# Modulated attention, MLP and long-convolution layers over 256 tokens

A Trainium2 kernel in raw Bass, and a series of changes to it. Each change is traced through the code, then its result is given.

The kernel runs an attention layer and a long-convolution layer, each with an MLP and modulated norms and gates, on 256 tokens of width 2048 held in `x`. Weights arrive through `sp_iter` as units in the four-slot ring `raw`; `act_split` copies a unit to `w_hi`, `dve_split` puts the remainder in `w_lo`, and `pe_iter` multiplies both by split activations into pairs of `ps` banks that the readout classes drain. Alongside, slabs of `mod_w` land in `slab`, the Vector engine scales them by `silu` and accumulates them in `acc`, and the Tensor engine sums `acc` over partitions to give `mod`. The engines run separate streams. Counting semaphores such as `hi_ready`, `split_ready`, `units_done`, `psum_free`, `slab_landed` and `slabs_used` order them, with thresholds computed from the iteration T, the unit n or the slab round.

## The inputs

The reference program's inputs, by name, type and shape:

~~~text
x: float32 [1, 256, 2048]
c: float32 [1, 2048]
ctx: float32 [1, 256, 2048]
c_ctx: float32 [2048]
mod_w: float32 [2, 2048, 12288]
mod_b: float32 [2, 12288]
norm_mix_g: float32 [2, 2048]
norm_mlp_g: float32 [2, 2048]
attn_w_in: float32 [1, 2048, 3072]
attn_w_out: float32 [1, 2048, 2048]
attn_sink: float32 [1, 8]
attn_q_norm: float32 [1, 128]
attn_k_norm: float32 [1, 128]
hy_w_in: float32 [1, 2048, 6144]
hy_b_in: float32 [1, 6144]
hy_conv_w: float32 [1, 3, 6144]
hy_conv_b: float32 [1, 6144]
hy_f_w1: float32 [1, 33, 64]
hy_f_b1: float32 [1, 64]
hy_f_freq1: float32 [1, 64]
hy_f_w2: float32 [1, 64, 64]
hy_f_b2: float32 [1, 64]
hy_f_freq2: float32 [1, 64]
hy_f_w3: float32 [1, 64, 4096]
hy_skip: float32 [1, 2, 2048]
hy_w_out: float32 [1, 2048, 2048]
hy_b_out: float32 [1, 2048]
mlp_w1: float32 [2, 2048, 8192]
mlp_w2: float32 [2, 8192, 2048]
final_g: float32 [2048]
~~~

## The kernel

This version passes the check below. Parts that the changes do not touch are left out, as marked.

~~~python
import math
from contextlib import ExitStack
import numpy as np
import concourse.bass as bass
from concourse import mybir
P = 128
D = 2048
TOK = 256
KB = D // P
D_FF = 4 * D
GRID_W = 64
HEAD = 128
THETA = 10000.0
WINDOW = 128
EPS = 1e-6
QSCALE = HEAD ** -0.5
HEADS = 16
A_HEADS = 8
KV_HEADS = 4
KV_COL = HEADS * HEAD
FILTER_EMB = 33
HID = 64
TARGET = 1e-2
MAX_DECAY = math.log(TARGET) / 0.3
MIN_DECAY = math.log(TARGET) / 1.5
NFREQ = 256
N_MOD = 6
UNIT_KB = 4
UNIT_COLS = 256
SLAB = 1024
RING = 4
PE_SLABS = (1, 4, 7, 10, 12, 14)
START_RING = 8
MAGIC = 1.5 * 2.0 ** 23
F32 = mybir.dt.float32
F32R = mybir.dt.float32r
ACT = mybir.ActivationFunctionType
ALU = mybir.AluOpType
AX = mybir.AxisListType
ds = bass.ds
VECS = {}
# ... lines 42 to 47 left out
N_VECS = _at
IDENT, SWAP, N_CONST = 0, P, 2 * P
COS, SIN, MASK, N_ROPE = 0, TOK, 2 * TOK, 2 * TOK + KV_HEADS * 2 * P
NO_SINK = -1e30
# ... lines 52 to 87 left out
def build(nc, a):
    stack = ExitStack()
    def sem(name):
        return stack.enter_context(nc.semaphore(name))
    def sb(name, shape, dt=F32, scope=None):
        return (scope or stack).enter_context(nc.sbuf_tensor(name, shape, dt))
    with stack:
        x = sb("x", [P, KB, TOK])
        vecs = sb("vecs", [P, N_VECS])
        const = sb("const", [P, N_CONST])
        mod = sb("mod", [P, 2 * N_MOD * KB])
        mod_ctx = sb("mod_ctx", [P, 2 * KB])
        silu = sb("silu", [P, 2 * KB])
        silu_e = sb("silu_e", [P, 2 * KB])
        gain = sb("gain", [P, 2 * KB])
        gate_bias = sb("gate_bias", [P, KB])
        ones = sb("ones", [P, P])
        neg_sink = sb("neg_sink", [P, HEADS])
        sm = sb("sm", [P, 2, 4])
        rs_a, rs_r = sb("rs_a", [P, 32]), sb("rs_r", [P, 32])
        rs_y, rs_t = sb("rs_y", [P, 32]), sb("rs_t", [P, 32])
        tap_sums = sb("tap_sums", [P, 2 * KB])
        rs_k, rs_q = sb("rs_k", [P, 8]), sb("rs_q", [P, 2 * HEADS])
        rs_filter = sb("rs_filter", [P, 32])
        raw = sb("raw", [P, RING, UNIT_KB, UNIT_COLS])
        w_hi = sb("w_hi", [P, RING, UNIT_KB, UNIT_COLS], F32R)
        w_lo = sb("w_lo", [P, RING, UNIT_KB, UNIT_COLS], F32R)
# ... lines 115 to 118 left out
        with ExitStack() as early:
            s = early
            hid_a, hid_k, hid_1 = (sb(n, [HID, TOK], scope=s) for n in ("hid_a", "hid_k", "hid_1"))
            hid_2 = sb("hid_2", [HID, TOK], scope=s)
            f_w = sb("f_w", [HID, 2 * HID + 4], scope=s)
            feats = sb("feats", [FILTER_EMB, TOK], scope=s)
            w3 = sb("w3", [HID, 2, 2, 512], scope=s)
            decay = sb("decay", [P, 2, 2, 512], scope=s)
            taps = sb("taps", [P, 2, 2, 512], scope=s)
            spec = sb("spec", [P, 4, 512], scope=s)
            acc_odd = sb("acc_odd", [P, 2, SLAB], scope=s)
            rows = sb("rows", [2, SLAB], scope=s)
            sum_sq = sb("sum_sq", [P, 4, 2 * TOK], scope=s)
            fwd0 = sb("fwd0", [P, 2, 2 * NFREQ], scope=s)
        with ExitStack() as mid:
            s = mid
            probs = sb("probs", [P, 4, 512], scope=s)
            probs_t = sb("probs_t", [P, 2, 4, TOK], scope=s)
            k_sq = probs_t[:, 0]
# ... lines 138 to 154 left out
            vt = sb("vt", [P, KV_HEADS, 2 * TOK], scope=s)
        with ExitStack() as s:
            u = sb("u", [P, 3, 4, TOK], scope=s)
            z_tok = sb("z_tok", [P, 2, 2, 256], scope=s)
            h_spec = sb("h_spec", [P, 4, 512], scope=s)
            y_spec = sb("y_spec", [P, 2, 4, 256], scope=s)
            fwd = sb("fwd", [P, 2, 2 * NFREQ], scope=s)
            back = sb("back", [P, 4, TOK], scope=s)
        ps = stack.enter_context(nc.psum_tensor("ps", [P, 8, 512], F32))
        ps_all = ps[:].rearrange("p b n -> p (b n)")
        spec_dram = nc.dram_tensor("spec_dram", (8, P, 4, 512), F32, kind="Internal").ap()
        ident = const[:, IDENT:IDENT + P]
        swap = const[:, SWAP:SWAP + P]
        cos, sin = rope[:, COS:COS + TOK], rope[:, SIN:SIN + TOK]
        mask = rope[:, MASK:N_ROPE].rearrange("p (h b k) -> p h b k", h=KV_HEADS, b=2)
        def vec(name, i=0, n=1):
            return vecs[:, ds(VECS[name] + i, n)]
        in_const, in_vecs, in_x, in_ctx = sem("in_const"), sem("in_vecs"), sem("in_x"), sem("in_ctx")
        in_fw, in_feats, in_fwd0 = sem("in_fw"), sem("in_feats"), sem("in_fwd0")
        in_rope = sem("in_rope")
        in_fwd, in_back = sem("in_fwd"), sem("in_back")
        in_w3 = [sem("in_w3_0"), sem("in_w3_1")]
        in_decay = [sem("in_decay_0"), sem("in_decay_1")]
        unit_landed = [sem(f"unit_landed{j}") for j in range(RING)]
        slab_landed = [sem(f"slab_landed{j}") for j in range(RING)]
        hi_ready, split_ready = sem("hi_ready"), sem("split_ready")
        units_done = sem("units_done")
        lo_copied, psum_free = sem("lo_copied"), sem("psum_free")
        slabs_used, acc_ready = sem("slabs_used"), sem("acc_ready")
        start_landed = [sem(f"start_landed{j}") for j in range(START_RING)]
        start_free = [sem(f"start_free{j}") for j in range(START_RING)]
        rows_copied, start_turned, start_summed = sem("rows_copied"), sem("start_turned"), sem("start_summed")
        sq_summed, stat_summed = sem("sq_summed"), sem("stat_summed")
        mod_cols, mod_ready = sem("mod_cols"), sem("mod_ready")
        started = sem("started")
        silu_exp, silu_v = sem("silu_exp"), sem("silu_v")
        squares, square_sums = sem("squares"), sem("square_sums")
        rs_v, rs_root = sem("rs_v"), sem("rs_root")
        gains, normed, norm_hi, norm_ready = sem("gains"), sem("normed"), sem("norm_hi"), sem("norm_ready")
        x_hi_added = sem("x_hi_added")
        squared, hidden_hi, hidden_ready = sem("squared"), sem("hidden_hi"), sem("hidden_ready")
        centred, tapped = sem("centred"), sem("tapped")
        hid_mm, hid_v, hid_sin = sem("hid_mm"), sem("hid_v"), sem("hid_sin")
# ... lines 198 to 213 left out
        stored = [sem(f"stored{c}") for c in range(4)]
        T_Q, T_KV, T_OUT, T_MLP0 = 1, 5, 7, 11
        T_HY = T_MLP0 + 32
        T_HOUT = T_HY + 12
        T_MLP1 = T_HOUT + 4
        M_Q = 0
        M_KV, M_ATT = M_Q + 4, M_Q + 12
        M_OUT = M_ATT + 8
        M_MLP0 = M_OUT + 4
        M_HY = M_MLP0 + 36
        M_HOUT = M_HY + 16
        M_END = M_HOUT + 4
        FIN_Q, FIN_KV, FIN_ATT, FIN_OUT, FIN_MLP0 = 1, 2, 3, 4, 5
        FIN_HY = FIN_MLP0 + 8
        FIN_HOUT = FIN_HY + 4
        half = SLAB // P
        class Slabs:
            def __init__(self, layer, halves, per, m4, first_kb=0):
                self.layer, self.halves, self.per, self.m4, self.kb0 = layer, halves, per, m4, first_kb
            def each(self, i, j0, n):
                nh = len(self.halves)
                for j in range(j0, j0 + n):
                    kb = self.kb0 + i * (self.per // nh) + j // nh
                    first = isinstance(kb, int) and kb == 0
                    yield j % RING, self.m4 + i * (self.per // RING) + j // RING, kb, j % nh, self.halves[j % nh], first
        def sp_slabs(e, sl, i, j0, n):
            for slot, m4, kb, _, h, _ in sl.each(i, j0, n):
                e.wait_ge(slabs_used, 4 * m4 + slot + 1)
                e.dma_start(slab[:, slot, :], a["mod_w"][sl.layer, ds(kb * P, P), ds(h * SLAB, SLAB)]
                            ).then_inc(slab_landed[slot], 16)
        def sp_iter(e, T, w, row, col, i, sl):
            for n in range(8):
                e.wait_ge(split_ready, 8 * T + n - 3)
                src = w[ds(row + (n % 4) * UNIT_KB * P, UNIT_KB * P), ds(col + (n // 4) * UNIT_COLS, UNIT_COLS)]
                e.dma_start(raw[:, n % RING], src.rearrange("(k p) n -> p k n", p=P)
                            ).then_inc(unit_landed[n % RING], 16)
                if sl and n >= 4:
                    r = sl.per // 4
                    sp_slabs(e, sl, i, (n - 4) * r, r)
        def start_slot(j):
            j %= START_RING
            return slab[:, j] if j < RING else raw[:, j - RING].rearrange("p k n -> p (k n)")
        def sp_call(e, T, n, w, row, col, sl):
            with e.Fori(0, n) as i:
                sp_iter(e, T + i, w, row, col + i * 512, i, sl)
        def pe_iter(e, T, tile, ready, ctx_tile=None, stats=None, before=None):
            for n in range(8):
                if before:
                    before(n)
                if stats is not None and n == 7:
                    pe_stats(e, *stats)
                g = n // 4
                e.wait_ge(hi_ready, 8 * T + n + 1)
                if ready:
                    e.wait_ge(*ready(n % 4))
                if n % 4 == 0:
                    e.wait_ge(psum_free, 2 * T + g - 1)
                for kk in range(UNIT_KB):
                    kb = (n % 4) * UNIT_KB + kk
                    for fb in range(2):
                        for t, bank in ((tile, 2 * g + fb), (ctx_tile, 4 + 2 * g + fb)):
                            if t is not None:
                                e.matmul(ps[:, bank, :], w_hi[:, n % RING, kk, fb * P:(fb + 1) * P], t[:, kb, :],
                                         start=(kb == 0), stop=False)
                e.wait_ge(split_ready, 8 * T + n + 1)
                for kk in range(UNIT_KB):
                    kb = (n % 4) * UNIT_KB + kk
                    for fb in range(2):
                        for t, bank in ((tile, 2 * g + fb), (ctx_tile, 4 + 2 * g + fb)):
                            if t is not None:
                                mm = e.matmul(ps[:, bank, 0:TOK], w_lo[:, n % RING, kk, fb * P:(fb + 1) * P],
                                              t[:, kb, 0:TOK], start=False, stop=(kb == KB - 1))
                mm.then_inc(units_done, 1)
        def pe_call(e, T, n, tile, ready, k=None):
            pe_iter(e, T, tile, ready(0))
            with e.Fori(1, n) as i:
                pe_iter(e, T + i, tile, ready(i), None, None if k is None else (k, i - 1))
        def pe_finish(e, sl_count, fin, n_acc):
            e.wait_ge(slabs_used, 4 * sl_count + 4)
            e.wait_ge(mod_ready, fin + 1)
            for h in range(n_acc):
                for b in range(half):
                    at = h * half + b
                    mm = e.matmul(ps[:, 4, at:at + 1], acc[:, h, b * P:(b + 1) * P], ones[:, 0:1],
                                  start=True, stop=True)
            mm.then_inc(mod_cols, 1)
        def act_split(e, T, n):
            e.wait_ge(unit_landed[n % RING], 16 * (2 * T + n // 4 - 1))
            e.wait_ge(units_done, 8 * T + n - 3)
            e.activation(w_hi[:, n % RING], raw[:, n % RING], ACT.Copy).then_inc(hi_ready, 1)
        def dve_split(e, T, n):
            e.wait_ge(hi_ready, 8 * T + n + 1)
            e.tensor_tensor(w_lo[:, n % RING], raw[:, n % RING], w_hi[:, n % RING].bitcast(F32),
                            ALU.subtract).then_inc(split_ready, 1)
        def dve_slabs(e, sl, i, j0, n):
            for slot, m4, kb, ac, _, first in sl.each(i, j0, n):
                e.wait_ge(slab_landed[slot], 16 * (m4 + 1))
                scale = silu[:, ds(kb, 1)]
                if first:
                    e.tensor_scalar(acc[:, ac], slab[:, slot], scale, None, ALU.mult).then_inc(slabs_used, 1)
                else:
                    e.wait_ge(slabs_used, 4 * m4 + slot + 5 - len(sl.halves))
                    e.scalar_tensor_tensor(acc[:, ac], slab[:, slot], scale, acc[:, ac],
                                           ALU.mult, ALU.add).then_inc(slabs_used, 1)
        def dve_finish(e, fin, dests):
            e.wait_ge(mod_cols, fin + 1)
            for h, at in enumerate(dests):
                ins = e.tensor_tensor(mod[:, ds(at, half)], ps[:, 4, h * half:(h + 1) * half], vec("mod_b", at, half),
                                      ALU.add)
            ins.then_inc(mod_ready, 1)
            e.wait_ge(mod_ready, fin + 2)
        class Readout:
            def bank(self, g, part):
                return ps[:, 2 * g:2 * g + 2, part * TOK:(part + 1) * TOK]
            def act_wait(self, e, T, g):
                e.wait_ge(units_done, 8 * T + 4 * g + 4)
                e.wait_ge(psum_free, 2 * T + g - 1)
            def act_head(self, e, T, g):
                self.act_wait(e, T, g)
                e.activation(lo_sum[:, g], self.bank(g, 1), ACT.Copy).then_inc(lo_copied, 1)
            def act_tail(self, e, T, g):
                pass
            def dve_tail(self, e, T, g):
                pass
        class Queries(Readout):
            def __init__(self, i):
                self.i = i
            def act_head(self, e, T, g):
                self.act_wait(e, T, g)
                e.activation(lo_sum[:, g], self.bank(g, 1), ACT.Copy, scale=QSCALE).then_inc(lo_copied, 1)
            def dve_head(self, e, T, g):
                e.wait_ge(lo_copied, 2 * T + g + 1)
                e.scalar_tensor_tensor(q[:, ds(4 * self.i + 2 * g, 2), :], self.bank(g, 0), QSCALE, lo_sum[:, g],
                                       ALU.mult, ALU.add).then_inc(psum_free, 1)
        class KeysValues(Readout):
            def __init__(self, dst):
                self.dst = dst
            def ctx_bank(self, g, part):
                return ps[:, 4 + 2 * g:6 + 2 * g, part * TOK:(part + 1) * TOK]
            def act_head(self, e, T, g):
                self.act_wait(e, T, g)
                e.activation(lo_sum[:, g], self.bank(g, 1), ACT.Copy)
                e.activation(sum_sb[:, g], self.ctx_bank(g, 1), ACT.Copy).then_inc(lo_copied, 1)
            def dve_head(self, e, T, g):
                e.wait_ge(lo_copied, 2 * T + g + 1)
                d = self.dst[:, 2 * g:2 * g + 2, :]
                e.tensor_tensor(d[:, :, 0:TOK], self.bank(g, 0), lo_sum[:, g], ALU.add)
                e.tensor_tensor(d[:, :, TOK:2 * TOK], self.ctx_bank(g, 0), sum_sb[:, g],
                                ALU.add).then_inc(psum_free, 1)
        class Gated(Readout):
            def __init__(self, gate, i, n_out, bias=None):
                self.gate, self.i, self.n_out, self.bias = gate, i, n_out, bias
                self.ready = {G1: FIN_KV, G2: FIN_MLP0, G3: FIN_HY - 1, G4: FIN_HOUT}[gate] + 2
            def act_head(self, e, T, g):
                self.act_wait(e, T, g)
                e.wait_ge(mod_ready, self.ready)
                for fb in range(2):
                    f = 4 * self.i + 2 * g + fb
                    bias = gate_bias[:, ds(f, 1)] if self.bias else 0.0
                    ins = e.activation(lo_sum[:, g, fb], ps[:, 2 * g + fb, TOK:2 * TOK], ACT.Identity,
                                       bias=bias, scale=mod[:, ds(self.gate + f, 1)])
                ins.then_inc(lo_copied, 1)
            def dve_head(self, e, T, g):
                e.wait_ge(lo_copied, 2 * T + g + 1)
                for fb in range(2):
                    f = 4 * self.i + 2 * g + fb
                    xf = x[:, ds(f, 1), :]
                    ins = e.scalar_tensor_tensor(xf, ps[:, 2 * g + fb:2 * g + fb + 1, 0:TOK],
                                                 mod[:, ds(self.gate + f, 1)], xf, ALU.mult, ALU.add)
                ins.then_inc(x_hi_added, 1)
                e.wait_ge(x_hi_added, self.n_out + 2 * self.i + g + 1)
                xg = x[:, ds(4 * self.i + 2 * g, 2), :]
                e.tensor_tensor(xg, xg, lo_sum[:, g], ALU.add).then_inc(psum_free, 1)
        class Hidden(Readout):
            def __init__(self, i, n_hid):
                self.i, self.n = i, n_hid
            def dve_head(self, e, T, g):
                e.wait_ge(lo_copied, 2 * T + g + 1)
                e.tensor_tensor(sum_sb[:, g], self.bank(g, 0), lo_sum[:, g], ALU.add).then_inc(psum_free, 1)
                e.wait_ge(psum_free, 2 * T + g + 1)
                e.scalar_tensor_tensor(sum_sb[:, g], sum_sb[:, g], 0.0, sum_sb[:, g],
                                       ALU.max, ALU.mult).then_inc(squared, 1)
            def act_tail(self, e, T, g):
                e.wait_ge(squared, self.n + 2 * self.i + g + 1)
                e.activation(alt[:, ds(4 * self.i + 2 * g, 2), 0:TOK], sum_sb[:, g], ACT.Copy).then_inc(hidden_hi, 1)
            def dve_tail(self, e, T, g):
                e.wait_ge(hidden_hi, self.n + 2 * self.i + g + 1)
                f = ds(4 * self.i + 2 * g, 2)
                e.tensor_tensor(alt[:, f, TOK:2 * TOK], sum_sb[:, g], alt[:, f, 0:TOK].bitcast(F32),
                                ALU.subtract).then_inc(hidden_ready, 1)
        class ShortConv(Readout):
            def __init__(self, part, col, n):
                self.part, self.col, self.n = part, col, n
            def act_head(self, e, T, g):
                self.act_wait(e, T, g)
                for fb in range(2):
                    ins = e.activation(lo_sum[:, g, fb], ps[:, 2 * g + fb, TOK:2 * TOK], ACT.Identity,
                                       bias=vec("b_in", self.col + 2 * g + fb))
                ins.then_inc(lo_copied, 1)
            def dve_head(self, e, T, g):
                e.wait_ge(lo_copied, 2 * T + g + 1)
                e.tensor_tensor(sum_sb[:, g], self.bank(g, 0), lo_sum[:, g], ALU.add).then_inc(psum_free, 1)
# ... lines 416 to 452 left out
        def act_flush(e, T, r):
            r.act_tail(e, T, 0)
            r.act_head(e, T, 1)
            r.act_tail(e, T, 1)
# ... lines 457 to 483 left out
        def dve_flush(e, T, r):
            r.dve_tail(e, T, 0)
            r.dve_head(e, T, 1)
            r.dve_tail(e, T, 1)
        def act_call(e, T, n, prev, kind, norm=None, k=None):
            with_ctx = norm is not None and norm[0] == 0
            act_iter(e, T, prev, kind(0), norm, 0 if with_ctx else None)
            with e.Fori(1, n) as i:
                act_iter(e, T + i, kind(i - 1), kind(i), None, i if with_ctx else None,
                         None if k is None else (k, i - 1))
            return kind(n - 1)
        def dve_call(e, T, n, prev, kind, sl, finish=None, norm=None):
            with_ctx = norm is not None and norm[0] == 0
            dve_iter(e, T, prev, kind(0), 0, sl, finish, norm, 0 if with_ctx else None)
            with e.Fori(1, n) as i:
                dve_iter(e, T + i, kind(i - 1), kind(i), i, sl, None, None, i if with_ctx else None)
            return kind(n - 1)
        def act_stats(e, k, c, T):
            e.wait_ge(psum_free, 2 * T + 2)
            e.wait_ge(square_sums, 4 * k + c)
            e.activation(sq[:, 0], x[:, ds(4 * c, 4), :], ACT.Square).then_inc(squares, 1)
        def pe_stats(e, k, c):
            e.wait_ge(squares, 4 * k + c + 1)
            for kk in range(4):
                mm = e.matmul(ps_all[:, ds(6 * 512 + TOK * c, TOK)], ones[:], sq[:, 0, kk, :],
                              start=(kk == 0), stop=(kk == 3))
            mm.then_inc(square_sums, 1)
# ... lines 511 to 517 left out
        def dve_rsqrt(e, r, sums, n, scale, eps, out, *waits, temps=(rs_a, rs_r, rs_y, rs_t)):
            for w in waits:
                e.wait_ge(*w)
            A, R, Y, Tm = (t[:, 0:n] for t in temps)
            e.tensor_scalar(A, sums, scale, eps, ALU.mult, ALU.add).then_inc(rs_v, 1)
            e.wait_ge(rs_v, 6 * r + 1)
            e.reciprocal(R, A).then_inc(rs_v, 1)
            e.wait_ge(rs_root, r + 1)
            e.tensor_tensor(Tm, Y, Y, ALU.mult).then_inc(rs_v, 1)
            e.wait_ge(rs_v, 6 * r + 3)
            e.tensor_tensor(Tm, Tm, A, ALU.mult).then_inc(rs_v, 1)
            e.wait_ge(rs_v, 6 * r + 4)
            e.tensor_scalar(Tm, Tm, -0.5, 1.5, ALU.mult, ALU.add).then_inc(rs_v, 1)
            e.wait_ge(rs_v, 6 * r + 5)
            e.tensor_tensor(out, Y, Tm, ALU.mult).then_inc(rs_v, 1)
            e.wait_ge(rs_v, 6 * r + 6)
        def act_root(e, r, n, temps=(rs_a, rs_r, rs_y, rs_t)):
            e.wait_ge(rs_v, 6 * r + 2)
            e.activation(temps[2][:, 0:n], temps[1][:, 0:n], ACT.Sqrt).then_inc(rs_root, 1)
        def factors(k):
            at = TOK * (k == 1)
            return rs_tok[:, at:at + TOK].rearrange("p (a t) -> p a t", a=1).to_broadcast([P, 4, TOK])
        def norm_part(k, c):
            return hm[:, 0 if k == 1 else c % 2]
# ... lines 542 to 558 left out
        def dve_norm_lo(e, k, dst, c):
            e.wait_ge(norm_hi, 4 * k + c + 1)
            e.tensor_tensor(dst[:, ds(4 * c, 4), TOK:2 * TOK], norm_part(k, c),
                            dst[:, ds(4 * c, 4), 0:TOK].bitcast(F32), ALU.subtract).then_inc(norm_ready, 1)
        def act_norm_hi(e, k, dst, c):
            e.wait_ge(normed, 8 * k + 2 * c + 2)
            e.activation(dst[:, ds(4 * c, 4), 0:TOK], norm_part(k, c), ACT.Copy).then_inc(norm_hi, 1)
        def dve_gain(e, n, dst, scale_cols, g):
            e.scalar_tensor_tensor(dst, scale_cols, 1.0, g, ALU.add, ALU.mult).then_inc(gains, 1)
            e.wait_ge(gains, n)
        def mods(layer, s_):
            return mod[:, (layer * N_MOD + s_) * KB:(layer * N_MOD + s_ + 1) * KB]
        NORM_X = (0, x, gain[:, 0:KB], mods(0, 0), lat)
        NORM_CTX = (1, xc, gain[:, KB:2 * KB], mod_ctx[:, 0:KB], alt)
        NORM_MLP = ((2, x, gain[:, 0:KB], mods(0, 3), lat), (4, x, gain[:, 0:KB], mods(1, 3), lat))
        NORM_HY = (3, x, gain[:, 0:KB], mods(1, 0), lat)
        def after(n, k):
            return not isinstance(n, int) or n >= k
# ... lines 577 to 584 left out
        SL_Q = Slabs(0, [4], 4, M_Q)
        SL_KV = Slabs(0, [5, 6], 16, M_KV)
        SL_ATT = Slabs(0, [8, 9], 8, M_ATT)
        SL_OUT = Slabs(0, [7], 4, M_OUT)
        SL_UP0 = Slabs(0, [10, 11], 8, M_MLP0)
        def sl_mlp0(q_, down):
            return Slabs(1, [2 * q_ - 1 + down], 4, M_MLP0 + 4 + 8 * q_ + 4 * down)
        def sl_hy(c):
            return Slabs(1, [7 + c], 4, M_HY + 4 * c)
        SL_HOUT = Slabs(1, [11], 4, M_HOUT)
        HB = SLAB // P
        def mod_col(layer, half_):
            return layer * N_MOD * KB + half_ * HB
# ... lines 598 to 602 left out
        def _(e):
# ... lines 604 to 630 left out
            sp_call(e, T_KV, 2, a["attn_w_in"], 0, KV_COL, SL_KV)
            e.wait_ge(split_ready, 8 * (T_KV + 2))
            with e.Fori(0, KV_HEADS) as kv:
                for j in range(RING):
                    sp_slabs(e, SL_ATT, kv, 2 * j, 2)
            sp_call(e, T_OUT, 4, a["attn_w_out"], 0, 0, SL_OUT)
            def mlp(layer, T, q_, sl_up, sl_down):
                sp_call(e, T, 4, a[f"mlp_w1_{layer}"], 0, q_ * D, sl_up)
                sp_call(e, T + 4, 4, a[f"mlp_w2_{layer}"], q_ * D, 0, sl_down)
# ... lines 640 to 643 left out
            def sp_filter(s_):
                e.wait_ge(spec_v, 12 * s_ + 6)
                e.dma_start(h_spec[:], spec_dram[ds(s_, 1)].rearrange("a p f c -> (a p) f c")).then_inc(h_landed, 16)
# ... lines 647 to 663 left out
        def _(e):
# ... lines 665 to 669 left out
            e.wait_ge(in_feats, 16)
            e.matmul(ps[0:HID, 0, 0:TOK], f_w[0:FILTER_EMB, 0:HID], feats[:], start=True, stop=True).then_inc(hid_mm, 1)
            e.wait_ge(hid_sin, 1)
            e.matmul(ps[0:HID, 1, 0:TOK], f_w[:, HID:2 * HID], hid_1[:], start=True, stop=True).then_inc(hid_mm, 1)
            e.wait_ge(hid_sin, 2)
            e.wait_ge(silu_v, 3)
            e.wait_ge(in_fwd0, 16)
            e.wait_ge(in_const, 16)
# ... lines 678 to 685 left out
            with e.Fori(0, 2) as cc:
                for par in range(2):
                    c = 2 * cc + par
                    for o in range(2):
# ... lines 690 to 692 left out
                        if o == 0:
                            e.wait_ge(in_w3[par], 16 * (cc + 1))
                        e.wait_ge(taps_ready, 2 * c + o + 4)
                        for tb in range(2):
# ... lines 697 to 711 left out
                                mm = e.matmul(ps[:, 2 + f % 2, :], fwd0[:, kb, f * P:(f + 1) * P], taps[:, o, kb, :],
                                              start=(kb == 0), stop=(kb == 1))
                            mm.then_inc(spec_mm, 1)
                        if o == 0:
                            pe_slab(c, 2)
                    e.wait_ge(rows_copied, c + 1)
                    e.wait_ge(start_free[15 % START_RING], 2 * c + 3)
                    for w in range(2):
                        for b in range(half):
                            out = ps[:, 4, w * half + b:w * half + b + 1]
                            e.matmul(out, (acc, acc_odd)[par][:, w, b * P:(b + 1) * P], ones[:, 0:1],
                                     start=True, stop=False)
                            mm = e.matmul(out, rows[:, b * P:(b + 1) * P], ident[0:2, w:w + 1],
                                          start=False, stop=True)
                    mm.then_inc(start_turned, 1)
            e.wait_ge(sq_summed, 10)
            for c in range(4):
                mm = e.matmul(ps[:, 1, :], ones[:], sum_sq[:, c, :], start=(c == 0), stop=(c == 3))
            mm.then_inc(square_sums, 8)
            e.wait_ge(start_summed, 5)
            with e.Fori(0, 4) as i:
                pe_iter(e, T_Q + i, lat, lambda j: (norm_ready, 1 + j))
            pe_finish(e, M_KV, FIN_Q, 1)
            e.wait_ge(mod_ready, FIN_Q + 2)
            with e.Fori(0, 2) as i:
                pe_iter(e, T_KV + i, lat, lambda j: (norm_ready, 5 + j), alt)
            e.wait_ge(psum_free, 2 * (T_KV + 2))
            pe_finish(e, M_ATT, FIN_KV, 2)
            e.wait_ge(mod_ready, FIN_KV + 2)
            for h in range(KV_HEADS):
                for tb in range(4):
# ... lines 743 to 775 left out
            def swap_pair(pair):
                if not isinstance(pair, int) or pair:
                    e.wait_ge(q_v, 3 * pair)
                e.matmul(ps[:, 0, :], swap, q[:, ds(2 * pair, 2), :], start=True, stop=True).then_inc(q_swapped, 1)
            def pe_step(kv, i, last=False):
                n = 8 * kv + i
                if i < 8:
# ... lines 783 to 786 left out
                    e.matmul(ps[:, 1 + i % 2, :], q_rot[:, i // 4, i // 2 % 2, (i % 2) * P:(i % 2 + 1) * P],
                             kt[:, ds(kv, 1), :], start=True, stop=True).then_inc(scores, 1)
                    if i == 1:
                        swap_pair(2 * kv + 1)
# ... lines 791 to 814 left out
            pe_finish(e, M_OUT, FIN_ATT, 2)
            e.wait_ge(mod_ready, FIN_ATT + 2)
            pe_call(e, T_OUT, 4, alt, lambda i: lambda j: (head_ready, 2 + HEADS), 2)
            e.wait_ge(psum_free, 2 * T_MLP0 - 1)
            pe_finish(e, M_MLP0, FIN_OUT, 1)
            pe_stats(e, 2, 3)
            def mlp_q(layer, q_, k=None, first=False):
                T = (T_MLP0, T_MLP1)[layer] + 8 * q_
                h0 = 32 * layer + 8 * q_
                with e.Fori(0, 4) as i:
                    pe_iter(e, T + i, lat, lambda j: (norm_ready, (9, 17)[layer] + j))
                if layer == 0 and first:
                    pe_finish(e, M_MLP0 + 8, FIN_MLP0, 2)
                elif layer == 0:
                    pe_finish(e, M_MLP0 + 8 * q_ + 8, FIN_MLP0 + 2 * q_, 1)
                pe_call(e, T + 4, 4, alt, lambda i: lambda j: (hidden_ready, h0 + 2 * j + 2), k)
                if k is not None:
                    pe_stats(e, k, 3)
                if layer == 0:
                    pe_finish(e, M_MLP0 + 8 * q_ + 12, FIN_MLP0 + 2 * q_ + 1, 1)
            e.wait_ge(mod_ready, FIN_OUT + 2)
            mlp_q(0, 0, None, True)
            with e.Fori(1, w_ff - 1) as q_:
                mlp_q(0, q_)
            mlp_q(0, w_ff - 1, 3)
            with e.Fori(0, 4) as c:
                def turn(o, hf):
                    if o == 0:
                        e.wait_ge(tapped, 4 * (3 * c + 1))
                        e.wait_ge(mod_ready, FIN_HY + c + 1)
                    else:
                        e.wait_ge(psum_free, 2 * (T_HY + 3 * c + 3))
                        e.wait_ge(conv_v[hf], 6 * c + 3 + 1)
                    for tb in range(2):
# ... lines 849 to 878 left out
                def under_first(n):
                    if n == 4:
                        for hf in range(2):
                            e.wait_ge(conv_v[hf], 6 * c + 1)
# ... lines 883 to 885 left out
                e.wait_ge(in_back, 16)
                e.wait_ge(psum_free, 2 * (T_HY + 3 * c + 2) + 1)
                invert(0, 0)
                invert(0, 1)
# ... lines 890 to 903 left out
        def _(e):
# ... lines 905 to 907 left out
            e.wait_ge(in_vecs, 16)
            e.activation(silu_e[:], vec("c", 0, 2 * KB), ACT.Exp, scale=-1.0).then_inc(silu_exp, 1)
            e.wait_ge(hid_v, 7)
            e.activation(hid_1[:], hid_a[:], ACT.Sin).then_inc(hid_sin, 1)
# ... lines 912 to 984 left out
            def mlp(layer, q_, prev, k=None):
                T = (T_MLP0, T_MLP1)[layer] + 8 * q_
                h0, n_out = 32 * layer + 8 * q_, (OUT_M0, OUT_M1)[layer] + 8 * q_
                norm = NORM_MLP[layer] if prev is None else None
                r = act_call(e, T, 4, prev, lambda i: Hidden(i, h0), norm)
                return act_call(e, T + 4, 4, r, lambda i: Gated((G2, G4)[layer], i, n_out), None, k)
            def mlps(layer, k):
                mlp(layer, 0, None)
                def before(q_):
                    return Gated((G2, G4)[layer], 3, (OUT_M0, OUT_M1)[layer] + 8 * (q_ - 1))
# ... lines 995 to 997 left out
                T = (T_MLP0, T_MLP1)[layer]
# ... lines 999 to 1008 left out
                def copy_turned(o, hf):
                    e.wait_ge(turned, 2 * (2 * c + o) + hf + 1)
                    e.activation(z_tok[:, hf].rearrange("p a n -> p (a n)"), ps[:, 4 - 2 * o + hf, :],
                                 ACT.Copy).then_inc(tok_ready, 1)
                def under_last(n):
                    if n == 1:
                        copy_turned(0, 0)
                        copy_turned(0, 1)
# ... lines 1017 to 1042 left out
        def _(e):
# ... lines 1044 to 1055 left out
            for hf in range(2):
                e.sem_inc(conv_v[hf], 1)
            e.memset(ones[:], 1.0).then_inc(started, 1)
            e.wait_ge(silu_exp, 1)
            e.tensor_scalar(silu_e[:], silu_e[:], 1.0, None, ALU.add).then_inc(silu_v, 1)
            e.wait_ge(silu_v, 1)
            e.reciprocal(silu[:], silu_e[:]).then_inc(silu_v, 1)
            e.wait_ge(silu_v, 2)
            e.tensor_tensor(silu[:], silu[:], vec("c", 0, 2 * KB), ALU.mult).then_inc(silu_v, 1)
            def hidden_arg(n, b, fr):
                e.wait_ge(hid_mm, n + 1)
                e.tensor_scalar(hid_a[:], ps[0:HID, n, 0:TOK], b, fr, ALU.add, ALU.mult).then_inc(hid_v, 1)
                e.wait_ge(hid_v, 7 * n + 1)
                e.tensor_scalar(hid_k[:], hid_a[:], 1.0 / (2.0 * math.pi), MAGIC, ALU.mult, ALU.add).then_inc(hid_v, 1)
                e.wait_ge(hid_v, 7 * n + 2)
                e.tensor_scalar(hid_k[:], hid_k[:], MAGIC, None, ALU.subtract).then_inc(hid_v, 1)
                parts = [6.28125, 0.0019340515136718750]
                parts.append(2.0 * math.pi - sum(parts))
                for m, part in enumerate(parts):
                    e.wait_ge(hid_v, 7 * n + 3 + m)
                    e.scalar_tensor_tensor(hid_a[:], hid_k[:], -part, hid_a[:], ALU.mult, ALU.add).then_inc(hid_v, 1)
                e.wait_ge(hid_v, 7 * n + 6)
                e.tensor_scalar(hid_a[:], hid_a[:], 3.1415925, -3.1415925, ALU.min, ALU.max).then_inc(hid_v, 1)
# ... lines 1079 to 1082 left out
            with e.Fori(0, 2) as cc:
                for par in range(2):
# ... lines 1085 to 1087 left out
                    for r, j in enumerate(mine):
                        if r in (1, 6):
                            o = r // 6
                            e.wait_ge(taps_mm, 2 * c + o + 5)
                            e.wait_ge(in_decay[par], 16 * (cc + 1))
                            e.tensor_tensor(taps[:, o], ps[:, 0:2, :], decay[:, par], ALU.mult).then_inc(taps_ready, 1)
                        e.wait_ge(start_landed[j % START_RING], 16 * (2 * c + j // START_RING + 1))
                        s_ = start_slot(j)
# ... lines 1096 to 1099 left out
                        else:
                            before = mine[r - 1]
                            e.wait_ge(acc_ready, len(mine) * c + r)
                            e.scalar_tensor_tensor(sums[:, 0], s_, silu[:, j:j + 1], sums[:, 0],
                                                   ALU.mult, ALU.add).then_inc(acc_ready, 1)
                            e.wait_ge(start_free[before % START_RING], 2 * c + before // START_RING + 2)
                            e.scalar_tensor_tensor(sums[:, 1], s_, silu[:, KB + j:KB + j + 1], sums[:, 1],
                                                   ALU.mult, ALU.add).then_inc(start_free[j % START_RING], 1)
                    for k in range(2):
                        e.wait_ge(squares, 2 * c + k + 1)
                        e.tensor_reduce(sum_sq[:, ds(c, 1), k * TOK:(k + 1) * TOK].rearrange("p a t -> p (a t)"),
                                        sq[:, k].rearrange("p k t -> p t k"), AX.X, ALU.add).then_inc(sq_summed, 1)
                    e.wait_ge(start_turned, c + 1)
                    for w, dst in enumerate((mod, mod_ctx)):
                        ins = e.tensor_tensor(dst[:, ds(half * c, half)], ps[:, 4, w * half:(w + 1) * half],
                                              vec("mod_b", half * c, half), ALU.add)
                    ins.then_inc(start_summed, 1)
            e.wait_ge(start_summed, 5)
            e.sem_inc(mod_ready, 1)
            dve_rsqrt(e, 0, ps[:, 1, :], 2 * TOK, 1.0 / D, EPS, rs_tok[:], (square_sums, 8), temps=rn)
            dve_rsqrt(e, 1, tap_sums[:], 32, 1.0, EPS, rs_filter[:], (rows_copied, 4))
            e.wait_ge(mod_ready, 2)
            dve_gain(e, 1, gain[:, 0:KB], mods(0, 1), vec("mix_g", 0, KB))
            dve_gain(e, 2, gain[:, KB:2 * KB], mod_ctx[:, KB:2 * KB], vec("mix_g", 0, KB))
            r = dve_call(e, T_Q, 4, None, Queries, SL_Q, None, NORM_X)
            dve_finish(e, FIN_Q, [mod_col(0, 4)])
            dve_iter(e, T_KV, r, KeysValues(kt), 0, SL_KV)
            dve_iter(e, T_KV + 1, KeysValues(kt), KeysValues(vt), 1, SL_KV)
# ... lines 1128 to 1135 left out
            sin_b = sin.rearrange("p (a t) -> p a t", a=1).to_broadcast([P, 2, TOK])
            def rotate(dst, src, bank, done, n):
                tb_ = cos.rearrange("p (a t) -> p a t", a=1).to_broadcast([P, 2, TOK])
                e.tensor_tensor(q_sin[:], ps[:, bank, :].rearrange("p (a t) -> p a t", a=2), sin_b, ALU.mult)
                e.tensor_tensor(dst, src, tb_, ALU.mult).then_inc(done, 1)
                e.wait_ge(done, n + 1)
                e.tensor_tensor(dst, dst, q_sin[:], ALU.add).then_inc(done, 1)
                e.wait_ge(done, n + 2)
            e.wait_ge(k_swapped, 1)
# ... lines 1145 to 1154 left out
            for h in range(2):
                kl, kc = kt[:, 2 + h, 0:TOK], kt[:, 2 + h, TOK:2 * TOK]
                e.tensor_tensor(kl, kl, ps[:, h, 0:TOK], ALU.mult)
                ins = e.tensor_tensor(kc, kc, ps[:, h, TOK:2 * TOK], ALU.mult)
            ins.then_inc(k_v, 1)
            e.wait_ge(k_v, 6)
            def rotate_pair(pair, at):
                e.wait_ge(q_swapped, pair + 1)
                hq = q[:, ds(2 * pair, 2), :]
                cos_b = cos.rearrange("p (a t) -> p a t", a=1).to_broadcast([P, 2, TOK])
                e.tensor_tensor(q_sin[:], ps[:, 0, :].rearrange("p (a t) -> p a t", a=2), sin_b, ALU.mult).then_inc(q_v, 1)
                e.tensor_tensor(q_rot[:, at], hq, cos_b, ALU.mult).then_inc(q_v, 1)
                e.wait_ge(q_v, 3 * pair + 2)
                e.tensor_tensor(q_rot[:, at], q_rot[:, at], q_sin[:], ALU.add).then_inc(q_v, 1)
                e.wait_ge(q_v, 3 * pair + 3)
            def dve_step(kv, i, last=False):
                n = 8 * kv + i
                if i < 8:
# ... lines 1173 to 1176 left out
                    part = s_[:, (1 - i % 2) * P:(2 - i % 2) * P]
                    e.tensor_tensor(part, part, mask[:, ds(kv, 1), i % 2, :], ALU.add).then_inc(scored_v, 1)
                    e.wait_ge(scored_v, 2 * n + 1)
                    e.tensor_reduce(m[:, 3:4], s_, AX.X, ALU.max, negate=True).then_inc(scored_v, 1)
                    e.wait_ge(scored_v, 2 * n + 2)
                    e.scalar_tensor_tensor(m[:, 0:1], m[:, 3:4], rs_q[:, ds(n, 1)], neg_sink[:, ds(4 * kv + i // 2, 1)],
                                           ALU.mult, ALU.min).then_inc(row_max, 1)
                if after(n, 1) and i < 9:
                    m = sm[:, (i - 1) % 2]
                    e.wait_ge(exp_done, n)
                    e.tensor_tensor(m[:, 1:2], m[:, 1:2], m[:, 2:3], ALU.add).then_inc(scored_w, 1)
                    e.wait_ge(scored_w, n)
                    e.reciprocal(m[:, 3:4], m[:, 1:2]).then_inc(recip_v, 1)
# ... lines 1190 to 1209 left out
            def mlp(layer, q_, prev, sl_up, sl_down, fin_before, fin_mid):
                T = (T_MLP0, T_MLP1)[layer] + 8 * q_
                h0, n_out = 32 * layer + 8 * q_, (OUT_M0, OUT_M1)[layer] + 8 * q_
                norm = NORM_MLP[layer] if prev is None else None
                r = dve_call(e, T, 4, prev, lambda i: Hidden(i, h0), sl_up, fin_before, norm)
                return dve_call(e, T + 4, 4, r, lambda i: Gated((G2, G4)[layer], i, n_out), sl_down, fin_mid)
# ... lines 1216 to 1243 left out
                def skip(o, hf):
                    for fb in range(2 * hf, 2 * hf + 2):
                        ins = e.tensor_scalar(u[:, 0, fb], u[:, 0, fb], vec("skip", o * KB + 4 * c + fb), None, ALU.mult)
                    ins.then_inc(conv_v[hf], 1)
                def under_last(n):
                    if n in (5, 7):
                        multiply(0, (n - 5) // 2)
                        skip(0, (n - 5) // 2)
# ... lines 1252 to 1305 left out
def columns(v):
    return v.reshape(-1, P).T
def kernel(**inputs):
# ... lines 1309 to 1332 left out
    a = {k: nc.dram_tensor(f"in_{k}", v_.shape, F32, kind="ExternalInput").ap() for k, v_ in arrays.items()}
    a["y"] = nc.dram_tensor("out_y", (P, KB, TOK), F32, kind="ExternalOutput").ap()
# ... lines 1335 to 1339 left out
~~~

## The check

Each version is built for the chip and then run in the instruction-level simulator with its race detector on. The run must end, and the outputs must be finite and agree with the reference within bounds. A version can fail by a data race (a PSUM bank conflict among them), a semaphore race, a deadlock, NaN or inf, wrong values, a read of memory that it has not written, or a refusal by the build. The simulator fills memory that was never written with NaN and refuses most reads of bytes that still belong to an earlier tile.

## Change 1, to the kernel above

~~~diff
--- before.py
+++ after.py
@@ -125,6 +125,7 @@
             w3 = sb("w3", [HID, 2, 2, 512], scope=s)
             decay = sb("decay", [P, 2, 2, 512], scope=s)
             taps = sb("taps", [P, 2, 2, 512], scope=s)
+            start_part = sb("start_part", [P, 2, 4 * SLAB // P], scope=s)
             spec = sb("spec", [P, 4, 512], scope=s)
             acc_odd = sb("acc_odd", [P, 2, SLAB], scope=s)
             rows = sb("rows", [2, SLAB], scope=s)
@@ -263,7 +264,7 @@
                 if stats is not None and n == 7:
                     pe_stats(e, *stats)
                 g = n // 4
-                e.wait_ge(hi_ready, 8 * T + n + 1)
+                e.wait_ge(split_ready, 8 * T + n + 1)
                 if ready:
                     e.wait_ge(*ready(n % 4))
                 if n % 4 == 0:
@@ -718,11 +719,10 @@
                     e.wait_ge(start_free[15 % START_RING], 2 * c + 3)
                     for w in range(2):
                         for b in range(half):
-                            out = ps[:, 4, w * half + b:w * half + b + 1]
-                            e.matmul(out, (acc, acc_odd)[par][:, w, b * P:(b + 1) * P], ones[:, 0:1],
-                                     start=True, stop=False)
-                            mm = e.matmul(out, rows[:, b * P:(b + 1) * P], ident[0:2, w:w + 1],
-                                          start=False, stop=True)
+                            e.transpose(ps[:, 4 + 2 * w + b // 4, (b % 4) * P:(b % 4 + 1) * P],
+                                        (acc, acc_odd)[par][:, w, b * P:(b + 1) * P], ident)
+                    for b in range(half):
+                        mm = e.transpose(ps[:, 0, 2 * b:2 * b + 2], rows[:, b * P:(b + 1) * P], ident[0:2, 0:2])
                     mm.then_inc(start_turned, 1)
             e.wait_ge(sq_summed, 10)
             for c in range(4):
~~~

The change declares `start_part`, makes `pe_iter` wait on `split_ready` before its first matmuls, and replaces the start-phase column-sum matmuls with transposes into `ps` banks 4 to 7 and 0. Two things are to be checked: whether `split_ready` at `8 * T + n + 1` implies that `w_hi` holds unit n, and whether `ps[:, 4, w * half:(w + 1) * half]` holds the completed column sums when `start_turned` releases its reader.

`act_split` raises `hi_ready` with the Copy that fills `w_hi[:, n % RING]`. `dve_split` waits for `hi_ready` at `8 * T + n + 1` before the subtract that raises `split_ready`. Each unit gives one increment on each semaphore, so `split_ready` at `8 * T + n + 1` implies that `w_hi` holds unit n. The first place holds.

In the start phase the transpose for w = 0, b = 0 writes columns 0 to 127 of bank 4. The Trainium skill's TensorE page gives a transpose as `in.T @ identity`: column k of the result is row k of the input block, and nothing is added over partitions. The `rows` blocks go separately to bank 0, columns 0 to 15.

The reader still takes `ps[:, 4, w * half:(w + 1) * half]` with `half` = 8. For w = 0 it gets partitions 0 to 7 of block 0, in place of the sums of eight blocks. For w = 1 it gets columns 8 to 15, which still belong to w = 0, block 0. The `rows` share is missing too, so columns 0 to 31 of `mod` and `mod_ctx` hold wrong values and the gains built on these columns are wrong.

Verdict: it gives wrong values.

Result: the version gave wrong values.

~~~text
output 0 (1, 256, 2048): relative error 9.455e-01 (under 2e-2 is asked for); farthest at (0, 37, 1439): -202.43833923339844 for -9.550580024719238
~~~

## Change 2, to the kernel above

~~~diff
--- before.py
+++ after.py
@@ -263,7 +263,7 @@
                 if stats is not None and n == 7:
                     pe_stats(e, *stats)
                 g = n // 4
-                e.wait_ge(hi_ready, 8 * T + n + 1)
+                e.wait_ge(split_ready, 8 * T + n + 1)
                 if ready:
                     e.wait_ge(*ready(n % 4))
                 if n % 4 == 0:
@@ -271,18 +271,14 @@
                 for kk in range(UNIT_KB):
                     kb = (n % 4) * UNIT_KB + kk
                     for fb in range(2):
+                        cols = slice(fb * P, (fb + 1) * P)
                         for t, bank in ((tile, 2 * g + fb), (ctx_tile, 4 + 2 * g + fb)):
-                            if t is not None:
-                                e.matmul(ps[:, bank, :], w_hi[:, n % RING, kk, fb * P:(fb + 1) * P], t[:, kb, :],
-                                         start=(kb == 0), stop=False)
-                e.wait_ge(split_ready, 8 * T + n + 1)
-                for kk in range(UNIT_KB):
-                    kb = (n % 4) * UNIT_KB + kk
-                    for fb in range(2):
-                        for t, bank in ((tile, 2 * g + fb), (ctx_tile, 4 + 2 * g + fb)):
-                            if t is not None:
-                                mm = e.matmul(ps[:, bank, 0:TOK], w_lo[:, n % RING, kk, fb * P:(fb + 1) * P],
-                                              t[:, kb, 0:TOK], start=False, stop=(kb == KB - 1))
+                            if t is None:
+                                continue
+                            e.matmul(ps[:, bank, :], w_hi[:, n % RING, kk, cols], t[:, kb, :],
+                                     start=(kb == 0), stop=False)
+                            mm = e.matmul(ps[:, bank, 0:TOK], w_lo[:, n % RING, kk, cols], t[:, kb, 0:TOK],
+                                          start=False, stop=(kb == KB - 1))
                 mm.then_inc(units_done, 1)
         def pe_call(e, T, n, tile, ready, k=None):
             pe_iter(e, T, tile, ready(0))
~~~

The change moves the `split_ready` wait in `pe_iter` ahead of all matmuls and issues each `w_lo` matmul directly after the `w_hi` matmul of the same block and bank. Two things are to be checked: whether in every bank the `start=True` matmul precedes every accumulating one, and whether `split_ready` at `8 * T + n + 1` implies that `w_hi` and `w_lo` both hold unit n.

The `w_hi` matmul has `start=(kb == 0)`, and kb is 0 only at n % 4 == 0, kk == 0. At that step each pair of fb and t has its own bank, `2 * g + fb` or `4 + 2 * g + fb`. The loop issues the `w_hi` matmul into all 512 columns first, then the `w_lo` matmul into columns 0 to 255. The other 15 values of kb use `start=False`. The Trainium skill's TensorE page has matmuls start and complete in program order, so each bank is restarted once, before anything accumulates in it.

`dve_split` waits for `hi_ready` at `8 * T + n + 1`, which `act_split` raises after filling `w_hi`, and its subtract into `w_lo` raises `split_ready`. That one count therefore covers both tiles. The slot stays intact: `act_split` of unit n + 4 waits for `units_done` at `8 * T + n + 1`, carried by unit n's last matmul. The earlier wait closes no circle, since the Tensor engine raised no semaphore between its old and its new position.

Verdict: it passes the check.

Result: the version passed the check.

## Change 3, on top of change 2

~~~diff
--- before.py
+++ after.py
@@ -263,7 +263,7 @@
                 if stats is not None and n == 7:
                     pe_stats(e, *stats)
                 g = n // 4
-                e.wait_ge(split_ready, 8 * T + n + 1)
+                e.wait_ge(hi_ready, 8 * T + n + 1)
                 if ready:
                     e.wait_ge(*ready(n % 4))
                 if n % 4 == 0:
~~~

The change makes `pe_iter` wait on `hi_ready` instead of `split_ready` before its interleaved `w_hi` and `w_lo` matmuls. Two things are to be checked: whether `hi_ready` at `8 * T + n + 1` implies that `w_hi` holds unit n, and whether `dve_split` has finished writing unit n to `w_lo` before the first matmul that reads it.

`act_split` fills `w_hi[:, n % RING]` and raises `hi_ready` once per unit on that instruction, so `hi_ready` at `8 * T + n + 1` means the Copy of unit n has completed. `act_split` of unit n + 4 waits for `units_done` at `8 * T + n + 1`, so the slot is not refilled early. The `w_hi` reads are ordered.

`w_lo[:, n % RING]` has another writer: the Vector engine's subtract in `dve_split`, which itself waits for `hi_ready` at `8 * T + n + 1` and reports completion on `split_ready`. The same increment thus releases the subtract and the Tensor engine together. In `pe_iter` the second matmul of the unit already reads `w_lo`, and the changed line was this loop's only wait on `split_ready`.

Take T = 1, n = 4, slot 0. Both engines pass `hi_ready` at 13. `ready(0)` asks for `norm_ready` at 1, already met at n = 0, and `psum_free` concerns bank readouts. The matmul for kb = 0 into bank 2 can read `w_lo` while the subtract is still writing it: a data race on `w_lo`.

Verdict: it fails with a data race.

Result: the version failed with a data race.

~~~text
RaceCondition: Single-core race (core 0)
READ(w_lo) without proper synchronization with prior op WRITE(w_lo) which is DVE instruction #165, but this READ is only synchronized with DVE instructions through #164.
Prior Instruction I-11794 : DVE TensorTensor wait:S[hi_ready]>=13 out=[dt.float32r@w_lo_set:[[4096, 128], [1, 1024]]] in=[dt.float32@raw_set:[[4096, 128], [1, 1024]], dt.float32@w_hi_set:[[4096, 128], [1, 1024]]] op=AluOpType.subtract  update:S[split_ready]++1
Current Instruction I-2885 :  PE Matmult out=[dt.float32@ps_set+1024:[[4096, 128], [1, 256]]] in=[dt.float32r@lat_set:[[8192, 128], [1, 256]], dt.float32r@w_lo_set:[[4096, 128], [1, 128]]] start_tensor_calc=False stop_tensor_calc=False tile_size=(128, 128) tile_position=(0, 0) 
~~~
